# A change to a kernel

A Trainium2 kernel in Tile. Each change is traced through the code before it is run; then its result is given, and at the end why.

## The inputs

From the reference program:

~~~python
D_MODEL = 1024
BATCH = 1
SEQ = 256
DEPTH = 1
D_INNER = D_MODEL
M_WIDTH = D_INNER // 2
M_HEADS = 4
M_HEAD_DIM = M_WIDTH // M_HEADS
H_WIDTH = D_INNER - M_WIDTH
H_GROUPS = 8
HYENA_ORDER = 2
N_DIR = 2
CHUNK = 128
FILTER_EMB = 33
FILTER_HIDDEN = 64
N_SIN = 3
DECAY_TARGET = 1e-2
FAST_DECAY_PCT = 0.3
SLOW_DECAY_PCT = 1.5
D_FF = 4 * D_MODEL
N_GATE = 2 * N_DIR * M_HEADS
EPS = 1e-6
OFF_MQ = 0
OFF_MK = OFF_MQ + M_WIDTH
OFF_HV = OFF_MK + M_WIDTH
OFF_HX1 = OFF_HV + H_WIDTH
OFF_HX2 = OFF_HX1 + H_WIDTH
N_CONV = OFF_HX2 + H_WIDTH
OFF_MV = N_CONV
OFF_MO = OFF_MV + M_WIDTH
OFF_GATE = OFF_MO + M_WIDTH
N_IN = OFF_GATE + N_GATE
MIX_WIDTH = D_MODEL
ATTN_WIDTH = MIX_WIDTH // 2
POOL_WIDTH = MIX_WIDTH - ATTN_WIDTH
N_HEADS = 8
HEAD_DIM = ATTN_WIDTH // N_HEADS
DILATED_BRANCHES = ((128, 1), (512, 4), (2048, 16))
MAX_SPAN = 2048
Q_BLOCK = 128
POOL_WINDOWS = (2, 4, 8, 16)
POOL_GROUP = POOL_WIDTH // len(POOL_WINDOWS)
PEER_HEADS = 8
PEER_NKEYS = 128
N_MOD = 6
def setup_inputs(seed=0):
    out = dict(first_inputs(seed))
    for name, value in second_inputs(seed + 1).items():
        if name != "x":
            out[name + "_2"] = value
    return out
def setup_inputs(seed=0):
    import zlib
    import numpy as np
    out = dict(_drawn_inputs(seed))
    spreads = {}
    factors = {'b_ada_2': 7.25, 'norm1_g_2': 7.321, 'pool_scale_2': 5.168, 'norm2_g_2': 4.818}
    for name, (base, spread) in spreads.items():
        noise = np.random.default_rng([zlib.crc32(name.encode()), seed]).standard_normal(out[name].shape)
        drawn = base * np.exp(spread * noise) if base else spread * noise
        out[name] = __import__('jax').numpy.asarray(drawn.astype(out[name].dtype))
    for name, factor in factors.items():
        out[name] = (out[name] * factor).astype(out[name].dtype)
    return out
~~~

## The kernel

This version passes the check below. Parts that the changes do not touch are left out, as marked.

~~~python
import math
from contextlib import ExitStack
import numpy as np
import concourse.bass as bass
import concourse.tile as tile
from concourse import mybir
F32 = mybir.dt.float32
F32R = mybir.dt.float32r
I32 = mybir.dt.int32
U32 = mybir.dt.uint32
BF = mybir.dt.bfloat16
AF = mybir.ActivationFunctionType
OP = mybir.AluOpType
AX = mybir.AxisListType
S = 256
D = 1024
EPS = 1e-6
MAGIC = 12582912.0
NEG = -1e30
NBLK = 128
LEAD = 28
SCRATCH = 44
_COLS = {}
def _cols_layout():
    if not _COLS:
        at = 0
        for name, n in (("mix_pre", 8), ("mlp_pre", 8), ("cw0", 20), ("cw1", 20), ("cw2", 20), ("cb", 20),
                        ("ynorm", 8), ("pool_scale", 4), ("c", 8), ("gate_b", 1), ("freq", 3), ("fb", 3),
                        ("norm1", 8), ("norm2", 8)):
            _COLS[name] = (at, at + n)
            at += n
        _COLS["all"] = (0, at)
    return _COLS
CHUNKS = (("conv", 10), ("mv", 2), ("mo", 2), ("wout", 4), ("w1", 16), ("w2", 16),
          ("qkvu", 8), ("wout2", 4), ("wq", 8))
def kernel_body(tc, A, out):
    nc = tc.nc
    V, SC, G, PE = nc.vector, nc.scalar, nc.gpsimd, nc.tensor
    PS = bass.MemoryType.PSUM
# ... lines 40 to 44 left out
    with ExitStack() as top:
        res = top.enter_context(tc.tile_pool(name="res", bufs=1))
        actp = top.enter_context(tc.tile_pool(name="actp", bufs=1))
        tiny = top.enter_context(tc.tile_pool(name="tiny", bufs=2))
        xstack = ExitStack()
        xp = xstack.enter_context(tc.tile_pool(name="xp", bufs=1))
        pacc = top.enter_context(tc.tile_pool(name="pacc", bufs=1, space=PS))
        rings = [3, 0, 0, 0]
        def cycle(i, names):
            rings[i] += 1
            return pacc.tile([128, 512], F32, name=names[rings[i] % len(names)])
        def bank():
            return cycle(1, [f"bank{i}" for i in range(rings[0])])
        def hbank():
            return cycle(2, ("acc0", "acc1"))
        def mbank():
            return cycle(3, ("acc2", "acc3", "bank3"))
        turn = [0]
        def aux():
            turn[0] += 1
            return pacc.tile([128, 512], F32, name=f"acc{turn[0] % 4}")
        x = [xp.tile([128, D], F32, name=f"x{t}") for t in range(2)]
        for t in range(2):
            nc.sync.dma_start(x[t], A["x"][t])
        cols = res.tile([128, colmap["all"][1]], F32, name="cols")
        nc.sync.dma_start(cols, A["cols"])
        cst = res.tile([128, 128], F32, name="cst")
        nc.sync.dma_start(cst, A["ident"])
        def col(name, i):
            a, _ = colmap[name]
            return cols[:, a + i:a + i + 1]
        ident = cst
        ones = res.tile([128, 128], F32, name="ones")
        V.memset(ones, 1.0)
        def rsqrt(dst, ss, n, scale):
            v = tiny.tile([128, 8], F32, name="rs_v")
            t = tiny.tile([128, 8], F32, name="rs_t")
            V.tensor_scalar(v[:, :n], ss, scale, EPS, op0=OP.mult, op1=OP.add)
            V.tensor_scalar(dst.bitcast(I32), v[:, :n].bitcast(I32), -0.5, float(0x5F3759DF),
                            op0=OP.mult, op1=OP.add)
            for _ in range(3):
                V.scalar_tensor_tensor(t[:, :n], dst, -0.5, dst, op0=OP.mult, op1=OP.mult)
                V.tensor_mul(t[:, :n], t[:, :n], v[:, :n])
                V.scalar_tensor_tensor(dst, t[:, :n], 1.5, dst, op0=OP.add, op1=OP.mult)
        def sum_squares(src, scr):
            ss = tiny.tile([128, 3], F32, name="ss")
            if isinstance(src, (list, tuple)):
                for i in range(2):
                    SC.activation(scr[:, 512 * i:512 * i + 512], src[i], AF.Square, accum_out=ss[:, i:i + 1])
                V.tensor_add(ss[:, 2:3], ss[:, 0:1], ss[:, 1:2])
            else:
                SC.activation(scr, src, AF.Square, accum_out=ss[:, 2:3])
            return ss[:, 2:3]
        def row_rstd(src, scr):
            r = tiny.tile([128, 1], F32, name="rstd")
            rsqrt(r, sum_squares(src, scr), 1, 1.0 / D)
            return r
        def act_tile():
            act_tile.t = actp.tile([128, 8, 2, 256], F32R, name="act")
            return act_tile.t[:, :, 0, :], act_tile.t[:, :, 1, :]
        def transposed(src, hi, lo, scale, ks=range(8)):
            for k in ks:
                if k % 2 == 0:
                    p = bank()
                q = p[:, (k % 2) * 256:(k % 2) * 256 + 256]
                for t in range(2):
                    PE.transpose(q[:, t * 128:t * 128 + 128], src[t][:, k * 128:k * 128 + 128], ident)
                s = scale(k)
                SC.activation(hi[:, k, :], q, AF.Copy, scale=s)
                V.scalar_tensor_tensor(lo[:, k, :], q, s, hi[:, k, :].bitcast(F32), op0=OP.mult, op1=OP.subtract)
        def transposed_tile(src, t, hi, lo, scale, ks=range(8), reverse=False):
            ts = slice(t * 128, t * 128 + 128)
            for k in ks:
# ... lines 118 to 128 left out
                else:
                    f = xp.tile([128, 128], F32, name="tr_f", bufs=2)
# ... lines 131 to 133 left out
        def bcast(name, parts=128, pool=res):
            a = A[name]
            n = a.shape[-1]
            t = pool.tile([parts, n], F32, name="bc_" + name)
            nc.sync.dma_start(t, bass.AP(tensor=a.tensor, offset=a.offset, ap=[[0, parts], [1, n]]))
            return t
        streams = ExitStack()
        raw = streams.enter_context(tc.tile_pool(name="raw", bufs=3, side="right"))
        whl = streams.enter_context(tc.tile_pool(name="whl", bufs=3, side="right"))
        more = ExitStack()
        whl2 = more.enter_context(tc.tile_pool(name="whl2", bufs=2, side="right"))
        ring = [0, [whl] * 3 + [whl2] * 2]
        def load(name, i):
            r = raw.tile([128, 2048], F32, name="raw")
            nc.sync.dma_start(r, A["ws"][base[name] + i])
            return r
        def split(r, half, eng=V):
            pool = ring[1][ring[0] % len(ring[1])]
            ring[0] += 1
            h = pool.tile([128, 1024], F32R, name="whi")
            l = pool.tile([128, 1024], F32R, name="wlo")
            src = r[:, half * 1024:half * 1024 + 1024]
            SC.copy(h, src)
            eng.tensor_sub(l, src, h.bitcast(F32))
            return h, l
        def chunk(r, eng=(V, V)):
            hs = [split(r, 0, eng[0]), split(r, 1, eng[1])]
            def at(c, n):
                h, l = hs[c // 1024]
                c %= 1024
                return h[:, c:c + n], l[:, c:c + n]
            return at
        def mm3(o, lh, ll, rh, rl, start, stop):
            PE.matmul(o, ll, rh, start=start, stop=False)
            PE.matmul(o, lh, rl, start=False, stop=False)
            PE.matmul(o, lh, rh, start=False, stop=stop)
        def chan_pair(w, act):
            p, (hi, lo) = bank(), act
            for u in range(2):
                for k in range(8):
                    mm3(p[:, u * 256:u * 256 + 256], *w(k * 256 + u * 128, 128), hi[:, k, :], lo[:, k, :],
                        k == 0, k == 7)
            return p[:, :256], p[:, 256:]
        silc = xp.tile([128, 8], F32, name="silc")
        units = [0]
        mcol = res.tile([128, 32], F32, name="mcol")
        g1 = xp.tile([128, D], F32, name="g1")
        g2keep = tc.dram_tile([128, D], F32, name="g2keep")
        MCOL = {0: 0, 1: 1, 3: 2, 4: 3}
        def ada(n):
            for _ in range(n):
                if units[0] == 48:
                    return
                v, k = divmod(units[0], 8)
                units[0] += 1
                if k == 0:
                    if v == 0:
                        SC.activation(silc, cols[:, colmap["c"][0]:colmap["c"][1]], AF.Silu)
                    ada.m = m = xp.tile([128, D], F32, name="mod")
                    G.memset(m, 0.0)
                    nc.sync.dma_start(m[0:1, :], A["b_ada"][:, v * D:v * D + D])
                m = ada.m
                r = xp.tile([128, D], F32, name="rada", bufs=2)
                nc.sync.dma_start(r, A["ada"][8 * v + k])
                SC.activation(r, r, AF.Copy, scale=silc[:, k:k + 1])
                G.tensor_add(m, m, r)
                if k < 7:
                    continue
                for n in range(2):
                    p = bank()
                    PE.matmul(p, ones, m[:, n * 512:n * 512 + 512], start=True, stop=True)
                    if v in (2, 5):
                        SC.copy((g1 if v == 2 else r)[:, n * 512:n * 512 + 512], p)
                    else:
                        for j in range(4):
                            dst = mcol[:, 8 * MCOL[v] + 4 * n + j:8 * MCOL[v] + 4 * n + j + 1]
                            V.tensor_tensor_reduce(r[:, j * 128:j * 128 + 128], p[:, j * 128:j * 128 + 128],
                                                   ident, op0=OP.mult, op1=OP.add, scale=1.0, scalar=0.0,
                                                   accum_out=dst)
                if v == 5:
                    nc.sync.dma_start(g2keep, r)
                if v in (1, 4):
                    a, b = colmap["norm1" if v == 1 else "norm2"]
                    dst = mcol[:, 8 * MCOL[v]:8 * MCOL[v] + 8]
                    V.scalar_tensor_tensor(dst, dst, 1.0, cols[:, a:b], op0=OP.add, op1=OP.mult)
        with ExitStack() as b1:
            p1 = b1.enter_context(tc.tile_pool(name="p1", bufs=1))
            s1 = b1.enter_context(tc.tile_pool(name="s1", bufs=2))
            pas = ExitStack()
            pa = pas.enter_context(tc.tile_pool(name="pa", bufs=1))
            filt = ExitStack()
            p0 = filt.enter_context(tc.tile_pool(name="p0", bufs=1, side="right"))
            wgate = raw.tile([128, 2048], F32, name="raw")
            nc.sync.dma_start(wgate[:, :1024], A["wg"])
            hn = act_tile()
            scr = [p0.tile([128, D], F32, name=n) for n in ("ev", "od")]
            for t in range(2):
                r = row_rstd(x[t], scr[t])
                V.tensor_scalar(x[t], x[t], r, None, op0=OP.mult)
            transposed(x, hn[0], hn[1], lambda k: col("mix_pre", k))
            g = p1.tile([128, 256], F32, name="g")
            h, l = split(wgate, 0)
            p = bank()[:, :256]
            for k in range(8):
                s = slice(k * 128, k * 128 + 128)
                mm3(p, h[:, s], l[:, s], hn[0][:, k, :], hn[1][:, k, :], k == 0, k == 7)
            SC.activation(g, p, AF.Identity, bias=col("gate_b", 0))
            gf, ab, bc, cm, av, nm = (p1.tile([64, 256], F32, name=n) for n in ("gf", "ab", "bc", "cm", "av", "nm"))
            V.tensor_copy(gf, g[64:])
            V.scalar_tensor_tensor(ab, gf, -1.0, gf, op0=OP.mult, op1=OP.max)
            SC.activation(ab, ab, AF.Exp, scale=-1.0)
            SC.activation(ab, ab, AF.Ln, bias=1.0)
            V.scalar_tensor_tensor(gf, gf, 0.0, ab, op0=OP.min, op1=OP.subtract)
            G.memset(bc, 0.0)
            G.memset(cm, 0.0)
            V.tensor_tensor_scan(bc[0:4], gf[0:4], gf[0:4], 0.0, op0=OP.add, op1=OP.bypass)
            V.tensor_tensor_scan(bc[32:36, ::-1], gf[32:36, ::-1], gf[32:36, ::-1], 0.0, op0=OP.add, op1=OP.bypass)
            V.tensor_sub(av, g[:64], bc)
            V.tensor_tensor_scan(cm[0:4], av[0:4], av[0:4], 0.0, op0=OP.max, op1=OP.bypass)
            V.tensor_tensor_scan(cm[32:36, ::-1], av[32:36, ::-1], av[32:36, ::-1], 0.0, op0=OP.max, op1=OP.bypass)
            V.scalar_tensor_tensor(nm, bc, -1.0, cm, op0=OP.mult, op1=OP.subtract)
            V.tensor_scalar(cm, cm, -1.0, None, op0=OP.mult)
            aT = p1.tile([128, 2, 36], F32, name="aT")
            enm = p1.tile([128, 2, 36], F32, name="enm")
            def gate_tokens():
                p = bank()
                for st in range(2):
                    for i, v in enumerate((av, nm)):
                        c = 128 * i + 64 * st
                        PE.transpose(p[:, c:c + 64], v[:, st * 128:st * 128 + 128], ident[:64, :64])
                pv = p[:, :256].rearrange("p (a s r) -> p a s r", a=2, s=2)
                V.tensor_copy(aT, pv[:, 0, :, :36])
                SC.activation(enm, pv[:, 1, :, :36], AF.Exp)
            cv = {}
            tok = {}
            def conv_chunk(j):
                later = []
                w = chunk(load("conv", j))
                for u, p in enumerate(chan_pair(w, hn)):
                    i = 2 * j + u
                    first = pa.tile([128, 256], F32, name=f"cv{i}") if i < 8 else s1.tile([128, 256], F32, name="cvh")
                    SC.activation(first, p, AF.Identity, scale=col("cw1", i), bias=col("cb", i))
                    V.scalar_tensor_tensor(first[:, 1:], p[:, :255], col("cw0", i), first[:, 1:], op0=OP.mult,
                                           op1=OP.add)
                    if i < 8:
                        cv[i] = first
                        V.scalar_tensor_tensor(first[:, :255], p[:, 1:], col("cw2", i), first[:, :255], op0=OP.mult,
                                               op1=OP.add)
                        SC.activation(first, first, AF.Silu)
                        continue
                    r = s1.tile([128, 256], F32, name="cvr", bufs=3)
                    V.scalar_tensor_tensor(r[:, :128], p[:, 1:129], col("cw2", i), first[:, :128], op0=OP.mult,
                                           op1=OP.add)
                    V.scalar_tensor_tensor(r[:, 255:128:-1], p[:, 129:], col("cw2", i), first[:, 128:255],
                                           op0=OP.mult, op1=OP.add)
                    V.tensor_copy(r[:, 128:129], first[:, 255:])
                    grp, c = divmod(i - 8, 4)
                    if c == 0:
                        tok[grp] = p1.tile([128, 2, 512], F32, name=f"tok{grp}")
                    later.append((grp, c, r))
                def tokens():
                    q = bank()
                    for u, (grp, c, r) in enumerate(later):
                        for t in range(2):
                            PE.transpose(q[:, (2 * u + t) * 128:(2 * u + t) * 128 + 128], r[:, t * 128:t * 128 + 128],
                                         ident)
                    grp, c, _ = later[0]
                    SC.copy(tok[grp][:, :, c * 128:c * 128 + 256].rearrange("p t (u c) -> p u t c", u=2),
                            q.rearrange("p (u t c) -> p u t c", u=2, t=2))
                return tokens
            def tok_major(name, evac):
                ps = [bank(), bank()]
                for c in range(2):
                    w = chunk(load(name, c))
                    for kk in range(4):
                        k = 4 * c + kk
                        for t in range(2):
                            s = slice(t * 128, t * 128 + 128)
                            mm3(ps[t], hn[0][:, k, s], hn[1][:, k, s], *w(kk * 512, 512), k == 0, k == 7)
                for t in range(2):
                    evac(t, ps[t])
            hyf = p0.tile([64, 256 + 64 * 3 + 2048], F32, name="hyf")
            nc.sync.dma_start(hyf, A["hyf"])
            tok4 = conv_chunk(4)
            fdft = p0.tile([128, 1024], F32, name="fdft")
            nc.sync.dma_start(fdft, A["fdft"])
            window = p0.tile([128, 1024], F32, name="window")
            nc.sync.dma_start(window, A["window"])
            masks = p0.tile([128, 256], F32, name="kk")
            nc.sync.dma_start(masks, A["masks"])
            dft = p1.tile([128, 1024], F32, name="dft")
            nc.sync.dma_start(dft, A["dft"])
            identb = p1.tile([128, 128], BF, name="identb")
            G.tensor_copy(identb, ident)
            maskb = p1.tile([128, 256], BF, name="maskb")
            G.tensor_copy(maskb, masks)
            gate_tokens()
            spec = {}
            prev = [hyf[:, 0:256]]
            def sine(i):
                p = hbank()[:64, :256]
                PE.matmul(p, hyf[:, 256 + 64 * i:320 + 64 * i], prev[0], start=True, stop=True)
                arg = p0.tile([64, 256], F32, name="arg")
                V.tensor_scalar(arg, p, col("fb", i)[:64], col("freq", i)[:64], op0=OP.add, op1=OP.mult)
                kk = p0.tile([128, 256], F32, name="kk")[:64]
                V.tensor_scalar(kk, arg, 1.0 / (2 * math.pi), MAGIC, op0=OP.mult, op1=OP.add)
                V.tensor_scalar(kk, kk, -MAGIC, None, op0=OP.add)
                V.scalar_tensor_tensor(arg, kk, -6.28125, arg, op0=OP.mult, op1=OP.add)
                V.scalar_tensor_tensor(arg, kk, -(2 * math.pi - 6.28125), arg, op0=OP.mult, op1=OP.add)
                V.tensor_scalar(arg, arg, 3.1415925, -3.1415925, op0=OP.min, op1=OP.max)
                nh = p0.tile([64, 256], F32, name="nh")
                SC.activation(nh, arg, AF.Sin)
                prev[0] = nh
            w4 = hyf[:, 448:]
            def filters(o):
                ev, od = (p0.tile([128, 2, 512], F32, name=n) for n in ("ev", "od"))
                for t in range(2):
                    pf, pb = hbank(), hbank()
                    ts = slice(t * 128, t * 128 + 128)
                    PE.matmul(pf, prev[0][:, ts], w4[:, o * 512:o * 512 + 512], start=True, stop=True)
                    PE.matmul(pb, prev[0][:, ts], w4[:, 1024 + o * 512:1536 + o * 512], start=True, stop=True)
                    kf, kb = (p0.tile([128, 512], F32, name=n) for n in ("kf", "kb"))
                    wn = window[:, t * 512:t * 512 + 512]
                    V.tensor_mul(kf, pf, wn)
                    V.tensor_mul(kb, pb, wn)
                    if t == 0:
                        nc.sync.dma_start(kb[0:1, :], A["filt_bias"][:, o * 512:o * 512 + 512])
                    G.tensor_add(ev[:, t], kf, kb)
                    G.tensor_sub(od[:, t], kf, kb)
                for i, src in enumerate((ev, od)):
                    for k in range(2):
                        p = hbank()
                        for t in range(2):
                            c = (2 * i + t) * 256 + k * 128
                            PE.matmul(p, fdft[:, c:c + 128], src[:, t], start=t == 0, stop=t == 1)
                        spec[o, k, i] = p1.tile([128, 512], F32, name=f"sp{o}{k}{i}")
                        SC.copy(spec[o, k, i], p)
            sine(0)
            tok4()
            tok5 = conv_chunk(5)
            ada(1)
            sine(1)
            conv_chunk(0)
            ada(1)
            tok5()
            sine(2)
            conv_chunk(1)
            ada(1)
            filters(0)
            conv_chunk(2)
            ada(1)
            filters(1)
            conv_chunk(3)
            ada(1)
            filt.close()
            hy = ExitStack()
            pb_ = hy.enter_context(tc.tile_pool(name="pb", bufs=2, side="right"))
            def fold(z):
                sd = pb_.tile([128, 2, 512], F32, name="sd")
                V.tensor_add(sd[:, 0], z[:, 0], z[:, 1])
                V.tensor_sub(sd[:, 1], z[:, 0], z[:, 1])
                return sd
            def hyena(o, z):
                sd = fold(z)
                ab_ = pb_.tile([128, 2, 2, 512], F32, name="ab", bufs=1)
                for k in range(2):
                    up, um = hbank(), hbank()
                    PE.matmul(up, dft[:, k * 128:k * 128 + 128], sd[:, k], start=True, stop=True)
                    PE.matmul(um, dft[:, 256 + k * 128:384 + k * 128], sd[:, 1 - k], start=True, stop=True)
                    kc, ks = spec[o, k, 0], spec[o, k, 1]
                    for i, (ka, kb) in enumerate(((kc, ks), (ks, kc))):
                        t0, t1 = (pb_.tile([128, 512], F32, name=n) for n in ("t0", "t1"))
                        V.tensor_mul(t0, um, kb)
                        V.tensor_mul(t1, up, ka)
                        if i == 0:
                            V.tensor_add(ab_[:, k, 0], t1, t0)
                        else:
                            V.tensor_sub(ab_[:, k, 1], t0, t1)
                pA, pB = hbank(), hbank()
                for i, p in enumerate((pA, pB)):
                    for k in range(2):
                        m = 512 + (256 * (i ^ k)) + k * 128
                        PE.matmul(p, dft[:, m:m + 128], ab_[:, k, i ^ k], start=k == 0, stop=k == 1)
                yA = pb_.tile([128, 512], F32, name="yA", bufs=1)
                SC.copy(yA, pA)
                zz = pb_.tile([128, 2, 512], F32, name="sd")
                V.tensor_add(zz[:, 0], yA, pB)
                V.tensor_sub(zz[:, 1], yA, pB)
                return zz
            mv = [pa.tile([128, 4, 129], F32, name=f"mv{t}") for t in range(2)]
            mo = [pa.tile([128, 512], F32, name=f"mo{t}") for t in range(2)]
            for t in range(2):
                G.memset(mv[t][:, :, 128:], 1.0)
            tok_major("mv", lambda t, p: SC.copy(mv[t][:, :, :128], p.rearrange("p (h c) -> p h c", h=4)))
            ada(2)
            blk = {(0, 0, 0): 0, (0, 0, 1): 128, (0, 1, 1): 256, (1, 0, 0): 0, (1, 1, 0): 128, (1, 1, 1): 256}
            yy = x
            def mlstm_weights(h):
                sp = mbank()
                for st in range(2):
                    PE.matmul(sp[:, st * 256:st * 256 + 256], cv[4 + h][:, st * 128:st * 128 + 128], cv[h],
                              start=True, stop=True)
                ws = []
                for d in range(2):
                    r = h + 32 * d
                    e = mbank()
                    sel = ident[:64, r:r + 1].to_broadcast([64, 128])
                    cols_of = ((0, 128, 0), (128, 384, 0)) if d else ((0, 256, 0), (256, 384, 128))
                    w = pa.tile([128, 384], F32, name="w", bufs=4)
                    for st, (a, b, t0) in enumerate(cols_of):
                        dg = 256 * st
                        PE.matmul(e[:, a:b], sel, cm[:, t0:t0 + b - a], start=True, stop=False)
                        PE.matmul(e[:, dg:dg + 128], identb, maskb[:, 128 * d:128 * d + 128], start=False, stop=True)
                        SC.activation(w[:, a:b], e[:, a:b], AF.Exp, bias=aT[:, st, r:r + 1])
# ... lines 448 to 451 left out
            def mlstm_heads(h, ws):
                hs = slice(h * 128, h * 128 + 128)
                for d in range(2):
# ... lines 455 to 463 left out
                    den = s1.tile([128, 2], F32, name="den")
# ... lines 465 to 467 left out
                    for t in range(2):
                        if d == 0:
                            SC.activation(yy[t][:, hs], nv[:, t, :128], AF.Copy, scale=den[:, t:t + 1])
                        else:
                            V.scalar_tensor_tensor(yy[t][:, hs], nv[:, t, :128], den[:, t:t + 1], yy[t][:, hs],
                                                   op0=OP.mult, op1=OP.add)
            z = hyena(0, tok[0])
            w0 = mlstm_weights(0)
            tok6 = conv_chunk(6)
            ada(1)
            mlstm_heads(0, w0)
            w1 = mlstm_weights(1)
            tok7 = conv_chunk(7)
            ada(1)
            tok6()
            mlstm_heads(1, w1)
            w2 = mlstm_weights(2)
            tok8 = conv_chunk(8)
            ada(1)
            tok7()
            V.tensor_mul(z, z, tok[1])
            z = hyena(1, z)
            mlstm_heads(2, w2)
            w3 = mlstm_weights(3)
            tok9 = conv_chunk(9)
            ada(1)
            tok8()
            mlstm_heads(3, w3)
            tok_major("mo", lambda t, p: SC.activation(mo[t], p, AF.Sigmoid))
            ada(2)
            tok9()
            V.tensor_mul(z, z, tok[2])
            for t in range(2):
                sq = pb_.tile([128, 512], F32, name="t0")
                SC.activation(sq, z[:, t], AF.Square)
                ss = s1.tile([128, 8], F32, name="hss")
                V.tensor_reduce(ss, sq.rearrange("p (g c) -> p g c", g=8), axis=AX.X, op=OP.add)
                rs = s1.tile([128, 8], F32, name="hrs")
# ... lines 506 to 511 left out
            for t in range(2):
                hm = yy[t][:, :512]
                V.tensor_mul(hm, hm, mo[t])
                sq = pb_.tile([128, 512], F32, name="t0")
                ss = s1.tile([128, 4], F32, name="gss")
# ... lines 517 to 519 left out
                rs = s1.tile([128, 4], F32, name="grs")
# ... lines 521 to 526 left out
            pe = b1.enter_context(tc.tile_pool(name="pe", bufs=1))
            for t in range(2):
                nc.sync.dma_start(x[t], A["x"][t])
            def out_proj(name, act, order, late):
                acc = [[pacc.tile([128, 512], F32, name=f"acc{2 * t + n}") for n in range(2)] for t in range(2)]
                ws = {}
                def part(c, t):
                    s = slice(t * 128, t * 128 + 128)
                    for kk in range(2):
                        for n in range(2):
                            mm3(acc[t][n], act[0][:, 2 * c + kk, s], act[1][:, 2 * c + kk, s],
                                *ws[c](kk * 1024 + n * 512, 512), c == order[0] and kk == 0,
                                c == order[-1] and kk == 1)
                for c in order[:-late]:
                    ws[c] = chunk(load(name, c))
                    for t in range(2):
                        part(c, t)
                for c in order[-late:]:
                    ws[c] = chunk(load(name, c))
                    part(c, 0)
                for c in order[-late:]:
                    part(c, 1)
                return acc
            def add_normed(t, acc, gain, scr, before=None):
                r = tiny.tile([128, 1], F32, name="rstd")
                ss = sum_squares(acc, scr)
                for n in range(2):
                    s = slice(n * 512, n * 512 + 512)
                    V.tensor_mul(scr[:, s], acc[n], gain[:, s])
                if before is None:
                    rsqrt(r, ss, 1, 1.0 / D)
                else:
                    b2 = tiny.tile([128, 1], F32, name="b2")
                    V.tensor_mul(b2, before, before)
                    V.tensor_mul(ss, ss, b2)
                    rsqrt(r, ss, 1, 1.0 / D)
                    V.tensor_mul(r, r, before)
                for n in range(2):
                    s = slice(n * 512, n * 512 + 512)
                    V.scalar_tensor_tensor(x[t][:, s], scr[:, s], r, x[t][:, s], op0=OP.mult, op1=OP.add)
            xs = [pe.tile([128, D], F32, name=f"xs{t}") for t in range(2)]
            gain = bcast("norm_mix_post", pool=pe)
            acc = out_proj("wout", yt, (2, 3, 0, 1), 2)
            ada(3)
            rings[0] = 4
            for t in range(2):
                add_normed(t, acc[t], gain, xs[t])
        with ExitStack() as b2:
            p2 = b2.enter_context(tc.tile_pool(name="p2", bufs=1))
            s2 = b2.enter_context(tc.tile_pool(name="s2", bufs=2))
            xs = [p2.tile([128, D], F32, name=f"xs{t}") for t in range(2)]
            gain = bcast("norm_mlp_post", pool=p2)
            hm = act_tile()
            r2 = []
            for t in range(2):
                transposed_tile(x[t], t, hm[0], hm[1], lambda k: (col("mlp_pre", k), None))
            for t in range(2):
                r = p2.tile([128, 1], F32, name=f"r2_{t}")
                rsqrt(r, sum_squares(x[t], xs[t]), 1, 1.0 / D)
                V.tensor_mul(r, r, r)
                r2.append(r)
            acc = [[pacc.tile([128, 512], F32, name=f"acc{2 * t + n}") for n in range(2)] for t in range(2)]
            for c in range(16):
                w1 = chunk(load("w1", c), (V, V) if c else (G, G))
                hs = []
                for u, p in enumerate(chan_pair(w1, hm)):
                    rl = s2.tile([128, 256], F32, name="relu")
                    SC.activation(rl, p, AF.Relu)
                    V.scalar_tensor_tensor(rl, p, 0.0, rl, op0=OP.max, op1=OP.mult)
                    hh = s2.tile([128, 256], F32R, name=f"hh{u}")
                    hl = s2.tile([128, 256], F32R, name=f"hl{u}")
                    SC.copy(hh, rl)
                    V.tensor_sub(hl, rl, hh.bitcast(F32))
                    hs.append((hh, hl))
                w = chunk(load("w2", c))
                order = [(kk, t) for kk in range(2) for t in range(2)]
                if c == 15:
                    order = [(kk, t) for t in range(2) for kk in range(2)]
                for kk, t in order:
                    s = slice(t * 128, t * 128 + 128)
                    for n in range(2):
                        mm3(acc[t][n], hs[kk][0][:, s], hs[kk][1][:, s], *w(kk * 1024 + n * 512, 512),
                            c == 0 and kk == 0, c == 15 and kk == 1)
                ada(2)
            for t in range(2):
                add_normed(t, acc[t], gain, xs[t], r2[t])
        xkeep = [tc.dram_tile([128, D], F32, name=f"xkeep{t}") for t in range(2)]
        with ExitStack() as b3:
            p3 = b3.enter_context(tc.tile_pool(name="p3", bufs=1))
            s3 = b3.enter_context(tc.tile_pool(name="s3", bufs=2))
            xs = [p3.tile([128, D], F32, name=f"xs{t}") for t in range(2)]
            def modulated(i):
                h = act_tile()
                for t in range(2):
                    r = row_rstd(x[t], xs[t])
                    for n in range(2):
                        s = slice(n * 512, n * 512 + 512)
                        V.tensor_scalar(xs[t][:, s], x[t][:, s], r, None, op0=OP.mult)
                    transposed_tile(xs[t], t, *h, lambda k: (mcol[:, 16 * i + 8 + k:16 * i + 9 + k],
                                                             mcol[:, 16 * i + k:16 * i + k + 1]))
                return h
            hn = modulated(0)
            dbias = p3.tile([128, 8, 384], F32, name="dbias")
            nc.sync.dma_start(dbias, A["dbias"])
            icnt = bcast("icnt", pool=p3)
            poolw = p3.tile([128, 4, 128], F32, name="poolw")
            nc.sync.dma_start(poolw, A["pool_w"])
            va = [p3.tile([128, 512], F32, name=f"va{t}") for t in range(2)]
            qk = [p3.tile([128, 256], F32, name=f"qk{i}") for i in range(8)]
            mt = [p3.tile([128, 8, 256], F32R, name="mt_" + n) for n in ("hi", "lo")]
            def queries(j):
                for u, p in enumerate(chan_pair(chunk(load("qkvu", j)), hn)):
                    SC.copy(qk[2 * j + u], p)
            def attention(t, hp, psum):
                n = 128 * (t + 1)
                ts = slice(t * 128, t * 128 + 128)
                po = psum()
                for u in range(2):
                    h = 2 * hp + u
                    us = slice(64 * u, 64 * u + 64)
                    sp = psum()
                    PE.matmul(sp[:, :n], qk[hp][us, ts], qk[4 + hp][us, :n], start=True, stop=True)
                    sc = s3.tile([128, 256], F32, name="sc")
                    mx = s3.tile([128, 4], F32, name="mx")
                    V.tensor_tensor_reduce(sc[:, :n], sp[:, :n], dbias[:, h, 128 * t:128 * t + n], op0=OP.add,
                                           op1=OP.max, scale=1.0, scalar=-3e38, accum_out=mx[:, 0:1])
                    V.tensor_scalar(mx[:, 1:2], mx[:, 0:1], -0.125, None, op0=OP.mult)
                    SC.activation(sc[:, :n], sc[:, :n], AF.Exp, scale=0.125, bias=mx[:, 1:2], accum_out=mx[:, 2:3])
                    V.reciprocal(mx[:, 3:4], mx[:, 2:3])
                    V.tensor_scalar(sc[:, :n], sc[:, :n], mx[:, 3:4], None, op0=OP.mult)
                    for st in range(t + 1):
                        PE.transpose(sp[:, 256 + st * 128:384 + st * 128], sc[:, st * 128:st * 128 + 128], ident)
                    pT = s3.tile([128, 256], F32, name="pT")
                    SC.copy(pT[:, :n], sp[:, 256:256 + n])
                    for st in range(t + 1):
                        PE.matmul(po[us, :128], va[st][:, h * 64:h * 64 + 64], pT[:, st * 128:st * 128 + 128],
                                  start=st == 0, stop=st == t)
                SC.copy(mt[0][:, hp, ts], po[:, :128])
                V.tensor_sub(mt[1][:, hp, ts], po[:, :128], mt[0][:, hp, ts].bitcast(F32))
            def pooling(j):
                for u, p in enumerate(chan_pair(chunk(load("qkvu", 6 + j)), hn)):
                    g = 2 * j + u
                    uu = s3.tile([128, 256], F32, name="uu")
                    SC.copy(uu, p)
                    cur = uu
                    for lev in range(g + 1):
                        sh = 1 << lev
                        nx = s3.tile([128, 256], F32, name="win")
# ... lines 675 to 677 left out
                    md = s3.tile([128, 256], F32, name="win")
# ... lines 679 to 686 left out
            for c in range(2):
                w = chunk(load("qkvu", 4 + c), (G, G))
                for kk in range(4):
                    k = 4 * c + kk
# ... lines 691 to 720 left out
        with ExitStack() as b4:
            lp = b4.enter_context(tc.tile_pool(name="lp", bufs=1))
            wk = b4.enter_context(tc.tile_pool(name="wk", bufs=2))
            wt = lp.tile([128, NBLK, 256], F32, name="wt")
            IJ = lp.tile([128, 2, 256], BF, name="IJ")
            GP = lp.tile([128, 3, 256], BF, name="GP")
            iotaj = lp.tile([128, 128, 4], BF, name="iotaj")
# ... lines 728 to 730 left out
            def scratch(n, dtype=F32):
                v = room[0][:, room[1]:room[1] + n]
                room[1] += n
                assert room[1] <= SCRATCH * 256
                return v if dtype is F32 else v.bitcast(dtype)
            iota16 = scratch(128, BF).rearrange("p (a s) -> p a s", a=16)
            G.iota(iota16, pattern=[[1, 16], [0, 16]], base=0, channel_multiplier=0,
                   allow_small_or_imprecise_dtypes=True)
            skT = scratch(256).rearrange("p (u n) -> p u n", u=2)
            nc.sync.dma_start(skT, A["subkeys"])
            scores = [scratch(2048).rearrange("p (c n) -> p c n", c=16) for _ in range(2)]
            qts = [scratch(256) for _ in range(4)]
            for j in range(8):
                ps = chan_pair(chunk(load("wq", j)), (hT_hi, hT_lo))
                for u, p in enumerate(ps):
                    c = 2 * j + u
# ... lines 747 to 755 left out
            sv, si, sif, tv, tp, ge, gate, m, d, gt, z = (
                scratch(n, ty) for n, ty in ((256, F32), (256, U32), (128, BF), (128, F32), (128, U32), (128, F32),
                                             (128, F32), (128, F32), (128, F32), (128, F32), (8, F32)))
            q, qf, ab, sel = (scratch(n, ty) for n, ty in ((512, U32), (512, F32), (128, BF), (256, F32)))
            tmps = [scratch(128) for _ in range(2)]
            turns = [0]
            def top16(vals, idx, src, n):
                turns[0] += 1
                tmp = tmps[turns[0] % 2]
                V.max(vals[:, 0:8], src)
                V.max_index(idx[:, 0:8], vals[:, 0:8], src)
                V.match_replace(tmp[:, :n], vals[:, 0:8], src, -3e38)
                V.max(vals[:, 8:16], tmp[:, :n])
                V.max_index(idx[:, 8:16], vals[:, 8:16], tmp[:, :n])
            def retrieve(t):
# ... lines 771 to 801 left out
                V.tensor_scalar(m, tp, 64.0, None, op0=OP.is_ge)
                ab_ = ab.rearrange("p (u s) -> p u s", u=2)
                for u, off in ((0, -12.0), (1, 0.0)):
                    V.scalar_tensor_tensor(d, qf_[:, 2 * u + 1], off, qf_[:, 2 * u], op0=OP.add, op1=OP.subtract)
# ... lines 806 to 825 left out
            def gate_parts(t0, src):
                V.tensor_copy(gt, src)
                for i in range(3):
                    V.tensor_copy(GP[:, i, t0:t0 + 128], gt)
                    if i < 2:
                        V.tensor_sub(gt, gt, GP[:, i, t0:t0 + 128])
            ex = b4.enter_context(tc.tile_pool(name="ex", bufs=4, side="right"))
            exh = b4.enter_context(tc.tile_pool(name="exh", bufs=3, side="right"))
            gps = ExitStack()
            gp = gps.enter_context(tc.tile_pool(name="gp", bufs=2, side="right"))
            blocks = {name: A[name].rearrange("(b p) d -> b p d", p=128) for name in ("ut", "v")}
            def stream(name, i, eng):
                r = ex.tile([128, D], F32, name="exr")
                nc.sync.dma_start(r, blocks[name][i])
                h = exh.tile([128, D], F32R, name="exh")
                SC.copy(h, r)
                l = exh.tile([128, D], F32R, name="exl")
                eng.tensor_sub(l, r, h.bitcast(F32))
                return h, l
            def expert_in(i, eng, n):
                h, l = stream("ut", i, eng)
                p = bank()[:, :256]
                for k in range(8):
                    s = slice(k * 128, k * 128 + 128)
                    mm3(p, h[:, s], l[:, s], hT[:, k, 0], hT[:, k, 1], k == 0, k == 7)
                if n < 256:
                    SC.activation(wt[:, i, n:], p[:, n:], AF.Gelu)
                if n:
                    f = wk.tile([128, 256], F32, name="f")[:, :n]
                    SC.activation(f, p[:, :n], AF.Gelu)
                    V.tensor_mul(wt[:, i, :n], wt[:, i, :n], f)
            def scatter(t0, n):
                oij = gp.tile([128, 2, 128, 4], BF, name="oij")
                og = gp.tile([128, 3, 128, 4], BF, name="og")
# ... lines 860 to 875 left out
            for i in range(NBLK):
                expert_in(i, G if (i % 4 if i < LEAD else i % 3 == 1) else V, 4 * groups)
                if i < LEAD:
                    for _ in range(-(-66 // LEAD)):
# ... lines 880 to 887 left out
            fin_p = b4.enter_context(tc.tile_pool(name="fin", bufs=1, side="right"))
            fin = bcast("final_g", pool=fin_p)
            g2 = fin_p.tile([128, D], F32, name="g2")
            nc.sync.dma_start(g2, g2keep)
            xt = [fin_p.tile([128, D], F32, name=f"xt{t}") for t in range(2)]
            for t in range(2):
                nc.sync.dma_start(xt[t], xkeep[t])
            act_tile()
            ws = act_tile.t
            y = [[pacc.tile([128, 512], F32, name=f"acc{2 * a + n}") for n in range(2)] for a in range(2)]
# ... lines 898 to 907 left out
            for t in range(2):
                o = ex.tile([128, D], F32, name="exr")
# ... lines 910 to 914 left out
                V.scalar_tensor_tensor(o, o, r, fin, op0=OP.mult, op1=OP.mult)
                nc.sync.dma_start(out[0, t * 128:t * 128 + 128, :], o)
def _constants():
    f = np.float32
# ... lines 919 to 922 left out
    natural = lambda m: m.T.reshape(2, 128, 256).transpose(1, 0, 2).reshape(128, 512)
    fdft = np.concatenate([natural(fn(np.outer(w, t))) for fn in (np.cos, np.sin)], axis=1)
    a = np.outer(w, i + 0.5)
    pm = [np.cos(a) + np.sin(a), np.cos(a) - np.sin(a)]
    back = lambda m: m.reshape(2, 128, 128).transpose(1, 0, 2).reshape(128, 256) / 512.0
    dft = np.concatenate([m.T for m in pm] + [back(m) for m in pm], axis=1)
    le = i[:, None] <= i[None, :]
    masks = np.concatenate([np.where(le, 0.0, NEG), np.where(le.T, 0.0, NEG)], axis=1)
    consts = {"ident": np.eye(128), "fdft": fdft, "dft": dft, "masks": masks}
    deltas = np.linspace(math.log(1e-2) / 1.5, math.log(1e-2) / 0.3, 512, dtype=f)
    t = np.linspace(0.0, 1.0, 256, dtype=f)
    win = np.exp(-t[:, None] * np.abs(deltas)[None, :]).astype(f)
    window = win.reshape(2, 128, 512).transpose(1, 0, 2).reshape(128, 1024)
    bands = 16
    a = (2.0 * math.pi * np.arange(256, dtype=f) / 256).astype(f)[:, None]
# ... lines 938 to 949 left out
    dbias = np.concatenate([bias[:, :128, :128], bias[:, 128:, :]], axis=2).transpose(1, 0, 2)
    return {n: v.astype(f) for n, v in consts.items()}, window, zt, icnt, np.ascontiguousarray(dbias)
def kernel(**inputs):
    import concourse.bacc as _bacc
    from concourse.bass_utils import run_bass_kernel_spmd as _run
    I = {k: np.asarray(v) for k, v in inputs.items()}
    f = np.float32
    def kcols(w, c0, n):
        return w[:, c0:c0 + n].reshape(8, 128, n).transpose(1, 0, 2)
    def krows(w, kk):
        n = w.shape[0] // (128 * kk)
        return list(w.reshape(n, kk, 128, w.shape[1]).transpose(0, 2, 1, 3))
# ... lines 962 to 991 left out
    cols = np.concatenate([parts[n] for n in lay if n != "all"], axis=1)
    consts, window, zt, icnt, dbias = _constants()
    w1p = np.zeros((64, 64), f)
    w1p[:33] = I["filt_w1"]
    hyf = np.concatenate([zt, w1p, I["filt_w2"], I["filt_w3"], I["filt_w4"]], axis=1)
    arrays = {
        "x": I["x"].reshape(2, 128, 1024), "cols": cols, **consts, "ws": ws, "wg": wg, "hyf": hyf,
        "window": window, "filt_bias": I["filt_bias"].reshape(1, 1024), "b_ada": I["b_ada_2"],
        "ada": I["w_ada_2"][0].reshape(8, 128, 6, 1024).transpose(2, 0, 1, 3).reshape(48, 128, 1024),
        "norm_mix_post": I["norm_mix_post"].reshape(1, -1), "norm_mlp_post": I["norm_mlp_post"].reshape(1, -1),
        "final_g": I["final_g_2"].reshape(1, -1), "dbias": dbias, "icnt": icnt,
# ... lines 1003 to 1008 left out
    args = {k: nc.dram_tensor("in_" + k, v.shape, mybir.dt.from_np(v.dtype), kind="ExternalInput").ap()
            for k, v in arrays.items()}
    out = nc.dram_tensor("out_0_dram", (1, 256, 1024), F32, kind="ExternalOutput").ap()
# ... lines 1012 to 1016 left out
~~~

## The check

Each version is built for the chip and then run in the instruction-level simulator with its race detector on. The run must end, and the outputs must be finite and agree with the reference within bounds. A version can fail by a data race, a semaphore race, a deadlock, NaN or inf, wrong values, a read of memory that it has not written, or a refusal by the build. The simulator fills memory that was never written with NaN and refuses most reads of bytes that still belong to an earlier tile. Tile gives a tile its slot at its first write; tiles of one tag take their slots in the order in which the code first writes them, while other ready work may be reordered; a deadlock over slots is found when the kernel is built.

## Change 1, to the kernel above

~~~diff
--- before.py
+++ after.py
@@ -238,7 +238,7 @@
                 s = slice(k * 128, k * 128 + 128)
                 mm3(p, h[:, s], l[:, s], hn[0][:, k, :], hn[1][:, k, :], k == 0, k == 7)
             SC.activation(g, p, AF.Identity, bias=col("gate_b", 0))
-            gf, ab, bc, cm, av, nm = (p1.tile([64, 256], F32, name=n) for n in ("gf", "ab", "bc", "cm", "av", "nm"))
+            gf, ab, bc, cm, av, nm = (p1.tile([64, 256], F32, name=n) for n in ("gf", "ab", "bc", "cm", "av", "ab"))
             V.tensor_copy(gf, g[64:])
             V.scalar_tensor_tensor(ab, gf, -1.0, gf, op0=OP.mult, op1=OP.max)
             SC.activation(ab, ab, AF.Exp, scale=-1.0)
@@ -268,7 +268,7 @@
             tok = {}
             def conv_chunk(j):
                 later = []
-                w = chunk(load("conv", j))
+                w = chunk(load("conv", j), (V, G))
                 for u, p in enumerate(chan_pair(w, hn)):
                     i = 2 * j + u
                     first = pa.tile([128, 256], F32, name=f"cv{i}") if i < 8 else s1.tile([128, 256], F32, name="cvh")
@@ -281,7 +281,7 @@
                                                op1=OP.add)
                         SC.activation(first, first, AF.Silu)
                         continue
-                    r = s1.tile([128, 256], F32, name="cvr", bufs=3)
+                    r = s1.tile([128, 256], F32, name="cvr", bufs=4)
                     V.scalar_tensor_tensor(r[:, :128], p[:, 1:129], col("cw2", i), first[:, :128], op0=OP.mult,
                                            op1=OP.add)
                     V.scalar_tensor_tensor(r[:, 255:128:-1], p[:, 129:], col("cw2", i), first[:, 128:255],
@@ -304,7 +304,7 @@
             def tok_major(name, evac):
                 ps = [bank(), bank()]
                 for c in range(2):
-                    w = chunk(load(name, c))
+                    w = chunk(load(name, c), (V, G))
                     for kk in range(4):
                         k = 4 * c + kk
                         for t in range(2):
@@ -315,19 +315,12 @@
             hyf = p0.tile([64, 256 + 64 * 3 + 2048], F32, name="hyf")
             nc.sync.dma_start(hyf, A["hyf"])
             tok4 = conv_chunk(4)
-            fdft = p0.tile([128, 1024], F32, name="fdft")
-            nc.sync.dma_start(fdft, A["fdft"])
-            window = p0.tile([128, 1024], F32, name="window")
-            nc.sync.dma_start(window, A["window"])
             masks = p0.tile([128, 256], F32, name="kk")
             nc.sync.dma_start(masks, A["masks"])
-            dft = p1.tile([128, 1024], F32, name="dft")
-            nc.sync.dma_start(dft, A["dft"])
             identb = p1.tile([128, 128], BF, name="identb")
             G.tensor_copy(identb, ident)
             maskb = p1.tile([128, 256], BF, name="maskb")
             G.tensor_copy(maskb, masks)
-            gate_tokens()
             spec = {}
             prev = [hyf[:, 0:256]]
             def sine(i):
@@ -345,6 +338,12 @@
                 SC.activation(nh, arg, AF.Sin)
                 prev[0] = nh
             w4 = hyf[:, 448:]
+            fdft = p0.tile([128, 1024], F32, name="fdft")
+            nc.sync.dma_start(fdft, A["fdft"])
+            window = p0.tile([128, 1024], F32, name="window")
+            nc.sync.dma_start(window, A["window"])
+            dft = p1.tile([128, 1024], F32, name="dft")
+            nc.sync.dma_start(dft, A["dft"])
             def filters(o):
                 ev, od = (p0.tile([128, 2, 512], F32, name=n) for n in ("ev", "od"))
                 for t in range(2):
@@ -369,16 +368,14 @@
                         spec[o, k, i] = p1.tile([128, 512], F32, name=f"sp{o}{k}{i}")
                         SC.copy(spec[o, k, i], p)
             sine(0)
+            tok5 = conv_chunk(5)
+            sine(1)
             tok4()
-            tok5 = conv_chunk(5)
-            ada(1)
-            sine(1)
             conv_chunk(0)
-            ada(1)
+            gate_tokens()
+            sine(2)
             tok5()
-            sine(2)
             conv_chunk(1)
-            ada(1)
             filters(0)
             conv_chunk(2)
             ada(1)
@@ -607,7 +604,7 @@
                     for n in range(2):
                         mm3(acc[t][n], hs[kk][0][:, s], hs[kk][1][:, s], *w(kk * 1024 + n * 512, 512),
                             c == 0 and kk == 0, c == 15 and kk == 1)
-                ada(2)
+                ada(3 if c < 9 else 1)
             for t in range(2):
                 add_normed(t, acc[t], gain, xs[t], r2[t])
         xkeep = [tc.dram_tile([128, D], F32, name=f"xkeep{t}") for t in range(2)]
~~~

### Trace

1. The diff, in order.
 - `nm` becomes a second tile of tag "ab" in `p1` (bufs=1, [64, 256] F32, 1 KiB a partition).
 - `conv_chunk` and `tok_major` pass `(V, G)`, so the subtraction of each second half moves to GpSimd.
 - Tag "cvr" in `s1` goes from 3 to 4 buffers.
 - The loads of `fdft`, `window` (`p0`) and `dft` (`p1`) move below `sine`.
 - `gate_tokens()` moves behind `conv_chunk(0)`.
 - `conv_chunk(5)` and `sine(1)` come before `tok4()`, `sine(2)` before `tok5()`, and three `ada(1)` calls go (after chunks 5, 0 and 1).
 - In the MLP, `ada(2)` becomes `ada(3 if c < 9 else 1)`.

2. Tag "ab": do `ab` and `nm` overlap in life? `ab` is first written by `V.scalar_tensor_tensor(ab, gf, -1.0, gf, ...)`, then changed by two activations, and last read in `V.scalar_tensor_tensor(gf, gf, 0.0, ab, ...)`. `nm` is first written by `V.scalar_tensor_tensor(nm, bc, -1.0, cm, ...)`, which is later in the code and depends, through `bc` and the scan over `gf`, on that last read. The slot is therefore released before `nm` asks for it, and no cycle arises. The later `ab_` of `hyena` lives in pool `pb`, and the `ab` of the last block is a scratch view. The printed readers of `nm` are those of `gate_tokens`, and nothing else takes tag "ab" in `p1` afterwards, so the data lasts until the moved call.

3. GpSimd in `split`: `eng.tensor_sub(l, src, h.bitcast(F32))`. The operands are `l` ("wlo", SBUF), a half of `raw` (SBUF) and `h` ("whi", SBUF). The Trainium skill's PSUM page bars GpSimd from PSUM; none of these is there. `SC.copy(h, src)` writes `h` first, and Tile places the cross-engine wait. The MLP already uses `(G, G)` with the same shapes. The neighbours on the Pool queue are the `G.tensor_add(m, m, r)` calls of `ada`, on other tiles. Sharing the port with VectorE costs time, not values.

4. Tag "cvr": how many tiles are live? `conv_chunk(4)` makes r for i=8 and 9, `conv_chunk(5)` for i=10 and 11, all before `tok4()` is traced. That is four, and bufs=4 holds them without needing any release. At chunks 6 and 7 the state is again four, with `tok6()` after chunk 7. Each r is read by the two transposes of its `tokens`, after which its slot is free. `tok[0]` is created at i=8 with c=0, and `tok4` fills columns 0 to 255, `tok5` columns 256 to 511; `hyena(0, tok[0])` comes later. Space: +1024 bytes in `s1`, -1024 bytes in `p1`, net 0.

5. Moved loads. `fdft` and `window` are first read in `filters(0)`, `dft` in `hyena(0, ...)`; the three DMAs are now issued before `def filters`, so each has its writer before any read. `masks` (tag "kk") is still written and copied to `maskb` before `sine(0)` first writes its own `kk`, so the order of that tag is unchanged. `sine` 0, 1, 2 still run in order through `prev[0]`, and `filters(0)` follows `sine(2)`.

6. Moved `gate_tokens()`: who reads `aT` and `enm` first? `mlstm_weights(0)` uses `aT[:, st, r:r + 1]`, after `hyena(0, ...)`, well after the new place. `av`, `nm` and `ident` are written long before. Its `bank()` tile is consumed by the copy to `aT` and the Exp to `enm`, both in the same call, so no bank is held over. The PSUM ring merely rotates in another order.

7. Now the `ada` units. One unit is one (v, k); `if units[0] == 48: return` bounds them, and 6 × 8 = 48 are needed. `range(n)` is evaluated once, so the inner `for n in range(2)` does not alter the count. Before the change:
 - chunks 5, 0, 1, 2, 3: 5;
 - after "mv": 2, making 7;
 - chunks 6, 7, 8, 9: 4, making 11;
 - after "mo": 2, making 13;
 - after "wout": 3, making 16;
 - MLP: 16 × 2 = 32, making exactly 48.

8. After the change:
 - chunks 2 and 3: 2;
 - "mv": 4;
 - chunks 6 to 9: 8;
 - "mo": 10;
 - "wout": 13;
 - MLP c=0 makes 16, c=4 makes 28, c=8 makes 13 + 27 = 40;
 - c=9 makes 41, c=15 makes 40 + 7 = 47.
 Does the last unit run? Units 0 to 46 are done; unit 46 is `divmod(46, 8)` = (5, 6), and at k=6 the code takes `if k < 7: continue`. Unit 47, (5, 7), is not reached by any printed call.

9. What hangs on unit 47? For v=5 only k=7 passes the `continue`; it runs the `ones` matmuls, `SC.copy(... r ...)`, and `if v == 5: nc.sync.dma_start(g2keep, r)`. That is the sole printed write of `g2keep`, a DRAM tile. The last block does `nc.sync.dma_start(g2, g2keep)` into the [128, D] tile `g2`. Hence that DMA reads 512 KiB that nothing wrote. The other five vectors finish: v=4 ends at unit 39, during c=8, before `modulated` and the later reader of its `mcol` columns; `g1` ends at unit 23.

10. Could an unseen line supply the unit? Parts between (506 to 526, and 691 to 720) are left out; no call there is visible, and the printed calls of the passing version add up to exactly 48, which leaves no need for one.

11. Weighing: tag sharing, the GpSimd subtractions, the four "cvr" buffers and the moved loads close. The missing 48th `ada` unit stands on every schedule: `g2keep` is read without ever having been written. If the read itself were let through, the NaN filling would follow into the output, but the unwritten read is met first. The forecast is a failure by a read of never-written memory at the load of `g2`.

Verdict before the run: it reads memory that it has not written, or goes out of bounds (chance of passing: 5 in 100).

### Result

The version produced NaN or inf.

~~~text
NonfiniteError: g2keep_94 has 131072 nan elements, 100%
~~~

## Trying a fix

Steps 8 and 9 already found this fault: the MLP leaves 47 of 48 `ada` units done, so unit 47 never writes `g2keep`. The message's `g2keep_94` with 131072 nan elements, 100%, is the whole [128, D] DRAM tile, 128 × 1024.

~~~diff
--- before.py
+++ after.py
@@ -605,5 +605,5 @@
                         mm3(acc[t][n], hs[kk][0][:, s], hs[kk][1][:, s], *w(kk * 1024 + n * 512, 512),
                             c == 0 and kk == 0, c == 15 and kk == 1)
-                ada(3 if c < 9 else 1)
+                ada(3 if c < 10 else 1)
             for t in range(2):
                 add_normed(t, acc[t], gain, xs[t], r2[t])
~~~

From 13 units, c=0 to 9 add 30, making 43, and c=10 to 14 add five, making 48. Unit 47 runs at c=14 and stores `g2keep` before its load; at c=15 the guard returns. Vector 4 still ends during c=8. No tile or buffer is added, and only the units from c=9 on move earlier. The remaining risk is a wrong value in the reordered front part, which the NaN may have hidden. Chance of passing: 91 in 100.

The patched version passed the check.

The run confirms the count: one more unit in the MLP lets the 48th run, and the check passes; the patched version was not run on a chip. The patch cures the fault. It gives up no part of the change except the exact `c < 9` split. One `ada(1)` put back among the removed calls would also supply the missing unit. The wrong value that the forecast left open did not appear.

## Why change 1 failed

The deciding rule comes from the code: all 48 units of `ada` must run before `g2keep` is read, because its only printed write hangs on the last one. The passing kernel was protected by an exact sum, 16 units before the MLP and 16 × 2 in it. The guard `if units[0] == 48: return` caps a surplus but does not make up a shortfall. Which instruction raised the message is not printed; likely the load of `g2`.

On a chip `g2` would hold whatever bytes lay in that DRAM instead of the gate vector: real harm by the code, though not run, and the lines that use `g2` are left out.

The trace in hindsight. The forecast was right about the failure and its cause, but not about its kind: the check reported NaN in `g2keep`, not a refused read. Steps 7 to 9 decided it, and their counts hold on recount.

Step 11 is false in "the unwritten read is met first": what was reported is the NaN filling of the DRAM tile. Its aside on the "NaN filling" came nearer, but the message names `g2keep` itself, not the output. Step 3 lists the neighbours on the Pool queue too narrowly: `filters` also puts `G.tensor_add(ev[:, t], kf, kb)` and `G.tensor_sub(od[:, t], kf, kb)` there, again on other tiles, so its conclusion stands.

Step 10 rested on left-out lines; the result settles that none supplies the missing unit. The pass of the patched version shows that the tag sharing, the GpSimd subtractions, the "cvr" buffers and the moved lines hid no second fault that the check finds.

To carry over. When a change moves or drops calls that advance a shared work counter, add up every call's share to the last unit and check that the unit whose write is read later still runs before that read. Expect a NaN report, not a refused read, where a never-written F32 DRAM tile is loaded in this checker.
